# A change to a kernel

A Trainium2 kernel in Tile. Each change is traced through the code before it is run; then its result is given, and at the end why.

## The inputs

From the reference program:

~~~python
D_MODEL = 1024
BATCH = 1
SEQ = 1024
DEPTH = 1
CHUNK = 64
D_MIX = D_MODEL
D_HGRN = D_MIX // 2
D_CONV = D_MIX - D_HGRN
HGRN_HEAD_DIM = 128
HGRN_HEADS = D_HGRN // HGRN_HEAD_DIM
CONV_WIDTH = 3
CONV_GROUPS = 8
EPS = 1e-6
IN_COLS = 4 * D_HGRN + 4 * D_CONV
kernel_name = "hgrn2_shortconv_parallel_hybrid"
_drawn_inputs = setup_inputs
def setup_inputs(seed: int = 0) -> dict:
    key = jax.random.key(seed)
    ks = jax.random.split(key, 9)
    f32 = jnp.float32
    x = jax.random.normal(ks[0], (BATCH, SEQ, D_MODEL), f32)
    norm_gain = 1.0 + 0.02 * jax.random.normal(ks[1], (DEPTH, D_MODEL), f32)
    w_in = jax.random.normal(ks[2], (DEPTH, D_MODEL, IN_COLS), f32) * D_MODEL ** -0.5
    lb_logits = 1.0 + 0.1 * jax.random.normal(ks[3], (DEPTH + 1, D_HGRN), f32)
    conv_w = jax.random.normal(ks[4], (DEPTH, CONV_WIDTH, D_CONV), f32) * CONV_WIDTH ** -0.5
    hgrn_norm_gain = 1.0 + 0.02 * jax.random.normal(ks[5], (DEPTH, D_HGRN), f32)
    conv_norm_gain = 1.0 + 0.02 * jax.random.normal(ks[6], (DEPTH, D_CONV), f32)
    w_out = jax.random.normal(ks[7], (DEPTH, D_MIX, D_MODEL), f32) * D_MIX ** -0.5
    final_norm_gain = 1.0 + 0.02 * jax.random.normal(ks[8], (D_MODEL,), f32)
    return {"x": x, "norm_gain": norm_gain, "w_in": w_in, "lb_logits": lb_logits,
            "conv_w": conv_w, "hgrn_norm_gain": hgrn_norm_gain,
            "conv_norm_gain": conv_norm_gain, "w_out": w_out,
            "final_norm_gain": final_norm_gain}
def setup_inputs(seed=0):
    import zlib
    import numpy as np
    out = dict(_drawn_inputs(seed))
    spreads = {}
    factors = {}
    for name, (base, spread) in spreads.items():
        noise = np.random.default_rng([zlib.crc32(name.encode()), seed]).standard_normal(out[name].shape)
        drawn = base * np.exp(spread * noise) if base else spread * noise
        out[name] = __import__('jax').numpy.asarray(drawn.astype(out[name].dtype))
    for name, factor in factors.items():
        out[name] = (out[name] * factor).astype(out[name].dtype)
    return out
~~~

## The kernel

This version passes the check below. Parts that the changes do not touch are left out, as marked.

~~~python
import heapq
from contextlib import ExitStack
import concourse.bass as bass
import concourse.tile as tile
from concourse import mybir
from concourse.masks import make_identity
from concourse._compat import with_exitstack
F32 = mybir.dt.float32
F32R = mybir.dt.float32r
I32 = mybir.dt.int32
AF = mybir.ActivationFunctionType
ALU = mybir.AluOpType
PSUM = bass.MemoryType.PSUM
P = 128
D = 1024
S = 1024
NK = D // P
NT = S // P
W = 512
NH = 4
CH = 64
# ... lines 22 to 59 stand in the diff
    dram = ctx.enter_context(tc.tile_pool(name="dram", bufs=2, space=bass.MemoryType.DRAM))
# ... lines 61 to 69 stand in the diff
        return psa.tile([P, W], F32, tag=f"ps{i}", name=name)
    def f32(ap):
        return ap.bitcast(F32)
    XH = const.tile([P, 7, 4, W], F32R, name="XH")
    XL = const.tile([P, 7, 4, W], F32R, name="XL")
    rst = const.tile([P, NT], F32, name="rst")
    vo = const.tile([P, NT, W], F32, name="vo")
    mb = const.tile([P, 4, S], F32, name="mb")
    col = const.tile([P, NCOL], F32, name="col")
    epsc = const.tile([P, 1], F32, name="epsc")
    ones = const.tile([P, 1], F32, name="ones")
    zeros = const.tile([P, 1], F32, name="zeros")
    ident = const.tile([P, P], F32, name="ident")
    pa = [bank_a(t, f"pv{t}") for t in range(4)]
    V.memset(zeros, 0.0)
    V.memset(epsc, EPS)
    V.memset(ones, 1.0)
    for _ in range(NWARM):
        T.matmul(pa[3][:, :P], zeros.to_broadcast([P, P]), zeros.to_broadcast([P, P]), start=True, stop=True)
    make_identity(nc, ident)
    x0 = {}
    def x_at(hf, k):
        return x0[k] if hf == 0 else mb[:, k % 4, (k // 4) * W:(k // 4 + 1) * W]
    def v_parts(hf, k):
# ... lines 94 to 102 stand in the diff
        else:
            hi = hip.tile([P, W], F32R, tag="hi", name=f"wvh{k}")
            lo = lop.tile([P, W], F32R, tag="lo", name=f"wvl{k}")
        raw = rawp.tile([P, W], F32, tag="raw", name=f"wv{k}")
        nc.sync.dma_start(raw, wv[k])
        split(hi, lo, raw)
        wvs[k] = hi, lo
    V_ORDER = [range(NK), [4, 5, 6, 7, 0, 1, 2, 3]]
    def load_x(hf, k):
        if hf == 0:
            x0[k] = t512(f"x0_{k}")
        at = x_at(hf, k)
        hi, lo = v_parts(hf, k)
        g = col[:, C_NG + k:C_NG + k + 1]
        nc.sync.dma_start(at, xT[k, :, hf * W:(hf + 1) * W])
        if hf == 0 and k == 0:
            nc.sync.dma_start(col, cols)
        A.activation(hi, at, AF.Copy, scale=g)
        V.scalar_tensor_tensor(lo, at, g, f32(hi), op0=ALU.mult, op1=ALU.subtract)
    ssx = const.tile([P, 2, 4], F32, name="ssx")
    ssy = const.tile([P, 4], F32, name="ssy")
    def row_sum(t):
        xr = vo[:, 2 * t:2 * t + 2, :]
        nc.sync.dma_start(xr, x[t * P:(t + 1) * P, :].rearrange("p (a c) -> p a c", c=W))
# ... lines 127 to 154 stand in the diff
        (h0, k0), (h1, k1), (h2, k2), op = SUMS[which]
        eng.tensor_tensor(x_at(h0, k + k0), x_at(h1, k + k1), x_at(h2, k + k2), op=op)
    def split_sum(which, k):
        h0, k0 = SUMS[which][0]
        split(XH[:, which, k, :], XL[:, which, k, :], x_at(h0, k + k0))
    def v_mms(hf, tiles, k):
        xh, xl = v_parts(hf, k)
        wh, wl = wvs[k]
        for t, p_ in enumerate(tiles):
            c = slice(t * P, (t + 1) * P)
# ... lines 165 to 191 stand in the diff
                    channel_multiplier=-1)
    bones = const.tile([P, 2], F32, name="bones")
    G.memset(bones, 0.0)
    G.memset(bones[0:64, 0:1], 1.0 / 64)
    G.memset(bones[64:128, 1:2], 1.0 / 64)
    NS = 3
# ... lines 198 to 203 stand in the diff
    V.tensor_tensor(lbt[:, 1], l0, lbt[:, 0], op=ALU.subtract)
    V.tensor_tensor(lbt[:, 2], l1, lbt[:, 0], op=ALU.subtract)
    ex = const.tile([P, 2, NH], F32, name="ex")
    A.activation(ex, lbt[:, 1:3], AF.Exp)
    V.tensor_tensor(lbt[:, 3], ex[:, 0], ex[:, 1], op=ALU.add)
    V.reciprocal(lbt[:, 3], lbt[:, 3])
    lb = const.tile([P, NH], F32, name="lb")
# ... lines 211 to 330 stand in the diff
            n_ = f"{h}_{pr}"
            kp, qp = gates[hf][0][:, a * P:(a + 1) * P], qhs[hf][:, a * P:(a + 1) * P]
            psc = psb.tile([P, 2, P], F32, tag="ps", name=f"psc{n_}")
# ... lines 334 to 342 stand in the diff
            qp = qhs[hf][:, a * P:(a + 1) * P]
            vp = vo[:, pr, h * P:(h + 1) * P]
            sc, state = scbuf[(h * NT + pr) % NS], states.get(pr)
            po = psb.tile([P, 2, P], F32, tag="ps", name=f"po{n_}")
            if pr < NT - 1:
                T.matmul(po[:, 1], kts[pr], vp, start=True, stop=True)
# ... lines 349 to 410 stand in the diff
            pss = psb.tile([P, 2, 4], F32, tag="ps", name=f"pss{nm}")
# ... lines 412 to 554 stand in the diff
    jobs = [(0, g) for g in groups] + [(1, [t]) for t in range(NT)]
    xres, r0, r1 = {}, {}, {}
    ssl = const.tile([P, 1], F32, name="ssl")
    def out_mms(ps, slots, n, ks, c0=0, c1=W):
        for k in ks:
            hi, lo = wo[n, k]
            wh, wl = hi[:, c0:c1], lo[:, c0:c1]
            for p_, t in zip(ps, slots):
                p_ = p_[:, c0:c1]
                c = slice(t % 4 * P, (t % 4 + 1) * P)
                xh, xl = mixed(XH, k, t // 4)[:, c], mixed(XL, k, t // 4)[:, c]
                pe.mm(p_, xh, wh, start=(k == OUT_ORDER[0]), stop=False)
                pe.mm(p_, xh, wl, start=False, stop=False)
                pe.mm(p_, xl, wh, start=False, stop=(k == OUT_ORDER[-1]))
    def residual(i):
        if i < len(jobs):
            n, g = jobs[i]
            for t in g:
                xres[n, t] = t512(f"xo{n}_{t}")
                nc.sync.dma_start(xres[n, t], x[t * P:(t + 1) * P, n * W:(n + 1) * W])
    residual(0)
    residual(1)
# ... lines 577 to 582 stand in the diff
            ps = []
# ... lines 584 to 598 stand in the diff
                    if n == 0:
                        r0[t] = vo[:, t, :]
                    else:
                        r1[t] = t512(f"r1_{t}")
                r = (r0 if n == 0 else r1)[t][:, c0:c1]
                V.tensor_tensor(r, po[:, c0:c1], xr[:, c0:c1], op=ALU.add)
                A.activation(xr[:, c0:c1], r, AF.Square, accum_out=ssr[:, n, t:t + 1] if c0 == 0 else ssl)
                if n == 0:
                    G.tensor_tensor(r, r, gf[0], op=ALU.mult)
                elif last:
                    V.tensor_tensor(r, r, gf[1][:, c0:c1], op=ALU.mult)
# ... lines 610 to 614 left out
        y0, y1 = t512(f"y0_{t}", "keep"), t512(f"y1_{t}", "keep")
        V.tensor_tensor(rc, ssr[:, 0, t:t + 1], ssr[:, 1, t:t + 1], op=ALU.add)
        if last:
            V.tensor_scalar(rc, rc, 1.0 / D, EPS, op0=ALU.mult, op1=ALU.add)
            A.activation(rc, ssl, AF.Sqrt, bias=rc, scale=1.0 / D)
            V.reciprocal(rc, rc)
            V.tensor_scalar(y0, r0[t], rc, None, op0=ALU.mult)
            nc.sync.dma_start(ot[:, :W], y0)
            A.activation(y1[:, :W // 2], r1[t][:, :W // 2], AF.Copy, scale=rc)
            V.tensor_scalar(y1[:, W // 2:], r1[t][:, W // 2:], rc, None, op0=ALU.mult)
            nc.sync.dma_start(ot[:, W:], y1)
        else:
            A.activation(rc, rc, AF.Sqrt, bias=epsc, scale=1.0 / D)
            V.reciprocal(rc, rc)
            V.scalar_tensor_tensor(y1, r1[t], rc, gf[1], op0=ALU.mult, op1=ALU.mult)
            A.activation(y0, r0[t], AF.Copy, scale=rc)
# ... lines 631 to 634 left out
def _pack(inputs):
# ... lines 636 to 649 left out
    lb = np.asarray(inputs["lb_logits"]).reshape(2, NH, P).transpose(2, 0, 1).reshape(P, 2 * NH)
    cw = np.asarray(inputs["conv_w"])[0].reshape(3, 4, P).transpose(2, 1, 0).reshape(P, 12)
# ... lines 652 to 676 left out
~~~

## The check

Each version is built for the chip and then run in the instruction-level simulator with its race detector on. The run must end, and the outputs must be finite and agree with the reference within bounds. A version can fail by a data race, a semaphore race, a deadlock, NaN or inf, wrong values, a read of memory that it has not written, or a refusal by the build. The simulator fills memory that was never written with NaN and refuses most reads of bytes that still belong to an earlier tile. Tile gives a tile its slot at its first write; tiles of one tag take their slots in the order in which the code first writes them, while other ready work may be reordered; a deadlock over slots is found when the kernel is built.

## Change 1, to the kernel above

~~~diff
--- before.py
+++ after.py
@@ -22,38 +22,50 @@
 EPS = 1e-6
 NWARM = 8
 STEP = 18
-NLAG = 30
-AHEAD = 200
-TLAG = 6
+LEAD = 5
+NHL = 6
 C_NG, C_HLB, C_CW, C_CG, C_HG = 0, 8, 16, 28, 32
 NCOL = 36
 A11, A12, A22, S1, S2, S3, S4 = range(7)
 OPERAND = {"M1": (A11, "B11"), "M2": (A12, "B21"), "M3": (S4, "B22"), "M4": (A22, "T4"), "M5": (S1, "T1"),
            "M6": (S2, "T2"), "M7": (S3, "T3")}
 ORDER = ["M1", "M5", "M2", "M6", "M3", "M4", "M7"]
-ORDER0 = ["M1", "M2", "M5", "M4", "M6", "M3", "M7"]
+PLAIN = ["P5", "P6", "P7", "P8", "P1", "P2", "P3", "P4"]
+OPERAND.update({"P1": (A11, "B11"), "P2": (A12, "B21"), "P3": (A11, "B12"), "P4": (A12, "B22"), "P5": (S3, "B11"),
+                "P6": (S4, "B21"), "P7": (S3, "B12"), "P8": (S4, "B22")})
 class Stream:
     def __init__(self, nc):
-        self.T, self.n, self.heap, self.seq = nc.tensor, 0, [], 0
+        self.T, self.n, self.heap, self.work, self.seq = nc.tensor, 0, [], [], 0
     def mm(self, *args, **kw):
         self.T.matmul(*args, **kw)
         self.n += 1
+        self.due()
         if self.heap and self.heap[0][0] <= self.n:
             heapq.heappop(self.heap)[2]()
+            self.due()
+    def due(self):
+        while self.work and self.work[0][0] <= self.n:
+            heapq.heappop(self.work)[2]()
     def later(self, delay, fn):
         heapq.heappush(self.heap, (self.n + delay, self.seq, fn))
         self.seq += 1
+    def at(self, delay, *fns):
+        for fn in fns:
+            heapq.heappush(self.work, (self.n + delay, self.seq, fn))
+            self.seq += 1
     def flush(self):
-        while self.heap:
-            heapq.heappop(self.heap)[2]()
+        while self.heap or self.work:
+            q = min((q for q in (self.work, self.heap) if q), key=lambda q: q[0][0])
+            self.n = max(self.n, q[0][0])
+            heapq.heappop(q)[2]()
 @with_exitstack
 def hybrid_block(ctx: ExitStack, tc: tile.TileContext, xT, x, wv, wpair, wout, cols, fgain, out):
     nc = tc.nc
     A, V, G, T = nc.scalar, nc.vector, nc.gpsimd, nc.tensor
     const = ctx.enter_context(tc.tile_pool(name="const", bufs=1))
-    hip = ctx.enter_context(tc.tile_pool(name="hip", bufs=6))
-    lop = ctx.enter_context(tc.tile_pool(name="lop", bufs=6))
-    rawp = ctx.enter_context(tc.tile_pool(name="rawp", bufs=4))
+    hip = ctx.enter_context(tc.tile_pool(name="hip", bufs=NHL))
+    lop = ctx.enter_context(tc.tile_pool(name="lop", bufs=NHL))
+    rawp = ctx.enter_context(tc.tile_pool(name="rawp", bufs=6))
     tmp = ctx.enter_context(tc.tile_pool(name="tmp", bufs=8))
     qk = ctx.enter_context(tc.tile_pool(name="qk", bufs=2))
     sm = ctx.enter_context(tc.tile_pool(name="sm", bufs=2))
@@ -61,9 +73,9 @@
     psa = ctx.enter_context(tc.tile_pool(name="psa", bufs=1, space=PSUM))
     psb = ctx.enter_context(tc.tile_pool(name="psb", bufs=2, space=PSUM))
     pst = ctx.enter_context(tc.tile_pool(name="pst", bufs=2, space=PSUM))
-    ctx.enter_context(tc.manual_schedule(engines={mybir.EngineType.PE, mybir.EngineType.SP}))
+    ctx.enter_context(tc.manual_schedule(engines={mybir.EngineType.PE, mybir.EngineType.SP, mybir.EngineType.Activation, mybir.EngineType.DVE, mybir.EngineType.Pool}))
     pe = Stream(nc)
-    BUFS = {"tmp": 8, "keep": 4, "cn": 3}
+    BUFS = {"tmp": 8, "keep": 3, "cn": 3}
     def t512(name, tag="tmp"):
         return tmp.tile([P, W], F32, tag=tag, name=name, bufs=BUFS[tag])
     def bank_a(i, name):
@@ -94,9 +106,9 @@
         b = ((S2, S1), (S3, S4))[hf][k // 4]
         return XH[:, b, k % 4, :], XL[:, b, k % 4, :]
     wvs = {}
-    def split(hi, lo, src, eng=V):
+    def split(hi, lo, src):
         A.copy(hi, src)
-        eng.tensor_tensor(lo, src, f32(hi), op=ALU.subtract)
+        V.tensor_tensor(lo, src, f32(hi), op=ALU.subtract)
     def load_wv(k):
         if k < 4:
             hi, lo = XH[:, A22, k, :], XL[:, A22, k, :]
@@ -127,28 +139,25 @@
         A.activation(xr, xr, AF.Square, accum_out=ssx[:, 0, t:t + 1])
     def half_row_sum(i):
         t, a = divmod(i, 2)
-        xr = t512(f"xr{i}", "keep" if i < 4 else "cn") if i < 7 else qk.tile([P, W], F32, tag="kh", name="xr7")
+        xr = t512(f"xr{i}", "keep" if i < 3 else "cn") if i < 6 else qk.tile([P, W], F32, tag="kh", name=f"xr{i}")
         nc.sync.dma_start(xr, x[(4 + t) * P:(5 + t) * P, a * W:(a + 1) * W])
         A.activation(xr, xr, AF.Square, accum_out=(ssy if a else ssx[:, 1])[:, t:t + 1])
     def stats(hf):
         r = rst[:, 4 * hf:4 * hf + 4]
-        with tc.high_priority(AHEAD):
-            if hf == 1:
-                V.tensor_tensor(ssx[:, 1], ssx[:, 1], ssy, op=ALU.add)
-            A.activation(r, ssx[:, hf], AF.Sqrt, bias=epsc, scale=1.0 / D)
-            V.reciprocal(r, r)
-    def normalise(hf):
-        pr = pst.tile([P, W], F32, tag="t", name=f"pr{hf}")
+        if hf == 1:
+            V.tensor_tensor(ssx[:, 1], ssx[:, 1], ssy, op=ALU.add)
+        A.activation(r, ssx[:, hf], AF.Sqrt, bias=epsc, scale=1.0 / D)
+        V.reciprocal(r, r)
+    prs = {}
+    def spread(hf):
+        prs[hf] = pst.tile([P, W], F32, tag="t", name=f"pr{hf}")
         for t in range(4):
-            T.transpose(pr[:, t * P:(t + 1) * P], rst[:, 4 * hf + t:4 * hf + t + 1].to_broadcast([P, P]), ident)
-        for k in (0, 4, 1, 5, 2, 6, 3, 7):
-            at = x_at(hf, k)
-            with tc.high_priority(AHEAD):
-                V.scalar_tensor_tensor(at, at, col[:, C_NG + k:C_NG + k + 1], pr, op0=ALU.mult, op1=ALU.mult)
-    def split_a(b, eng, ks=range(4)):
-        for k in ks:
-            at = x_at(*{A11: (0, k), A12: (0, k + 4), A22: (1, k + 4)}[b])
-            split(XH[:, b, k, :], XL[:, b, k, :], at, eng)
+            T.transpose(prs[hf][:, t * P:(t + 1) * P], rst[:, 4 * hf + t:4 * hf + t + 1].to_broadcast([P, P]), ident)
+    def normalise(hf, k):
+        at = x_at(hf, k)
+        V.scalar_tensor_tensor(at, at, col[:, C_NG + k:C_NG + k + 1], prs[hf], op0=ALU.mult, op1=ALU.mult)
+    def split_a(b, k, fn=split):
+        fn(XH[:, b, k, :], XL[:, b, k, :], x_at(*{A11: (0, k), A12: (0, k + 4), A22: (1, k + 4)}[b]))
     SUMS = {S3: ((0, 0), (0, 0), (1, 0), ALU.subtract), S1: ((1, 0), (1, 0), (1, 4), ALU.add),
             S2: ((1, 4), (1, 4), (0, 0), ALU.subtract), S4: ((0, 4), (0, 4), (1, 4), ALU.subtract)}
     def x_sum(which, k, eng):
@@ -165,27 +174,8 @@
             pe.mm(p_, xh[:, c], wh, start=(k == V_ORDER[hf][0]), stop=False)
             pe.mm(p_, xh[:, c], wl, start=False, stop=False)
             pe.mm(p_, xl[:, c], wh, start=False, stop=(k == V_ORDER[hf][-1]))
-    def v_out(hf, tiles):
-        for t, p_ in enumerate(tiles):
-            with tc.high_priority(AHEAD):
-                A.activation(vo[:, 4 * hf + t, :], p_, AF.Copy, scale=rst[:, 4 * hf + t:4 * hf + t + 1])
-    pe.later(7 * 12 + 6, lambda: normalise(0))
-    for k in range(NK):
-        load_wv(k)
-        load_x(0, k)
-        if 2 <= k < 6:
-            row_sum(k - 2)
-        if k == NK - 1:
-            stats(0)
-        v_mms(0, pa, k)
-    for i, k in enumerate(V_ORDER[1]):
-        load_x(1, k)
-        if 1 <= i < 5:
-            half_row_sum(2 * i - 2)
-            half_row_sum(2 * i - 1)
-    stats(1)
-    pe.later(24, lambda: normalise(1))
-    pb = [psb.tile([P, W], F32, tag="ps", name=f"pv{t}") for t in range(4, 6)]
+    def v_out(hf, t, p_):
+        A.activation(vo[:, 4 * hf + t, :], p_, AF.Copy, scale=rst[:, 4 * hf + t:4 * hf + t + 1])
     mask = const.tile([P, P], F32, name="mask")
     G.memset(mask, 1.0)
     G.affine_select(out=mask, in_=mask, pattern=[[1, P]], compare_op=ALU.is_ge, fill=0.0, base=0,
@@ -198,6 +188,20 @@
     scbuf = [const.tile([P, P], F32, name=f"sc{i}") for i in range(NS)]
     for s_ in scbuf:
         G.memset(s_, 0.0)
+    pe.later(7 * 12 + 6, lambda: spread(0))
+    for k in range(NK):
+        load_wv(k)
+        load_x(0, k)
+        if 2 <= k < 6:
+            row_sum(k - 2)
+        if k == 6:
+            stats(0)
+        if k == NK - 1:
+            load_x(1, V_ORDER[1][0])
+            load_x(1, V_ORDER[1][1])
+            half_row_sum(0)
+            half_row_sum(1)
+        v_mms(0, pa, k)
     lbt = const.tile([P, 4, NH], F32, name="lbt")
     l0, l1 = col[:, C_HLB:C_HLB + NH], col[:, C_HLB + NH:C_HLB + 2 * NH]
     V.tensor_tensor(lbt[:, 0], l0, l1, op=ALU.max)
@@ -211,120 +215,141 @@
     V.tensor_tensor(lb, ex[:, 0], lbt[:, 3], op=ALU.mult)
     oml = const.tile([P, NH], F32, name="oml")
     V.tensor_scalar(oml, lb, -1.0, 1.0, op0=ALU.mult, op1=ALU.add)
-    noml = const.tile([P, NH], F32, name="noml")
-    V.tensor_scalar(noml, oml, -1.0, None, op0=ALU.mult)
     npair = wpair.shape[0]
-    wops = {}
-    def prep(n):
-        b = {}
-        for name, i in (("b11", 0), ("b12", 1), ("b21", 3), ("b22", 2)):
-            b[name] = rawp.tile([P, W], F32, tag="raw", name=f"{name}_{n}")
-            nc.sync.dma_start(b[name], wpair[n, i])
-        ops = {}
-        def part(name, src):
-            hi = hip.tile([P, W], F32R, tag="hi", name=f"h{name}_{n}")
-            lo = lop.tile([P, W], F32R, tag="lo", name=f"l{name}_{n}")
-            split(hi, lo, src)
-            ops[name] = hi, lo
-        def diff(name, a, b_):
-            t = pst.tile([P, W], F32, tag="t", name=f"{name}_{n}")
-            V.tensor_tensor(t, a, b_, op=ALU.subtract)
-            return t
-        t = {}
-        def operand(name):
-            if name not in t:
-                t[name] = {
-                    "T1": lambda: diff("t1", b["b12"], b["b11"]),
-                    "T2": lambda: diff("t2", b["b22"], operand("T1")),
-                    "T3": lambda: diff("t3", b["b22"], b["b12"]),
-                    "T4": lambda: diff("t4", b["b21"], operand("T2")),
-                }.get(name, lambda: b[name.lower()])()
-            return t[name]
-        for step in ORDER0 if n == 0 else ORDER:
-            part(OPERAND[step][1], operand(OPERAND[step][1]))
-        wops[n] = ops
-    def product(ps, a, w, first):
+    products = [(0, m) for m in PLAIN] + [(n, m) for n in range(1, npair) for m in ORDER]
+    raws, sums, ops = {}, {}, {}
+    def fetch(n, *names):
+        for name in names:
+            raws.setdefault(n, {})[name] = rawp.tile([P, W], F32, tag="raw", name=f"{name}_{n}")
+            nc.sync.dma_start(raws[n][name], wpair[n, ("B11", "B12", "B22", "B21").index(name)])
+    def t_sum(n, name):
+        b = raws[n]
+        x, y = {"T1": ("B12", "B11"), "T2": ("B22", "T1"), "T3": ("B22", "B12"), "T4": ("B21", "T2")}[name]
+        sums[n, name] = pst.tile([P, W], F32, tag="t", name=f"{name}_{n}")
+        V.tensor_tensor(sums[n, name], b[x], b[y] if y in b else sums[n, y], op=ALU.subtract)
+    def split_w(g):
+        n, step = products[g]
+        name = OPERAND[step][1]
+        src = raws[n][name] if name in raws[n] else sums[n, name]
+        hi = hip.tile([P, W], F32R, tag="hi", name=f"h{name}_{n}")
+        lo = lop.tile([P, W], F32R, tag="lo", name=f"l{name}_{n}")
+        A.copy(hi, src)
+        pe.at(4, lambda: V.tensor_tensor(lo, src, f32(hi), op=ALU.subtract))
+        ops[n, name] = hi, lo
+    def prepare(g):
+        if g >= len(products):
+            return
+        n, step = products[g]
+        if n == 0:
+            return
+        name = OPERAND[step][1]
+        if name[0] == "T" and (n, name) not in sums:
+            if name == "T4" and (n, "T2") not in sums:
+                t_sum(n, "T2")
+            t_sum(n, name)
+        pe.at(3, lambda: split_w(g))
+        if n + 1 < npair and step in ("M6", "M7"):
+            some = {"M6": ("B11", "B12", "B21"), "M7": ("B22",)}[step]
+            pe.at(4, lambda: fetch(n + 1, *[b for b in some if b not in raws.get(n + 1, {})]))
+    def product(ps, a, w, first, last=True, resumed=False):
         wh_, wl_ = w
-        more = {} if first else {"skip_group_check": True}
+        more = {} if not resumed else {"skip_group_check": True}
         for k in range(4):
             c = slice(k * P, (k + 1) * P)
             pe.mm(ps, wh_[:, c], XH[:, a, k, :], start=(first and k == 0), stop=False, **more)
             pe.mm(ps, wh_[:, c], XL[:, a, k, :], start=False, stop=False, **more)
-            pe.mm(ps, wl_[:, c], XH[:, a, k, :], start=False, stop=(k == 3), **more)
-    free = [2, 0, 3, 1]
-    def pair(n, c11, c12, c22, c21, mid=None):
-        ops = wops.pop(n)
-        ib, id_, ia, ie = free
-        free[:] = [ia, id_, ie, ib]
-        def keep(name, ps):
-            t = t512(f"{name}_{n}", "keep")
-            with tc.high_priority(AHEAD):
-                A.copy(t, ps)
-            return t
-        banks = {key: bank_a(i, f"p{key}_{n}") for key, i in (("b", ib), ("d", id_), ("a", ia), ("e", ie))}
-        kept = {}
-        for i, step in enumerate(ORDER0 if n == 0 else ORDER):
-            key, first, name = {"M1": ("b", True, "m1"), "M2": ("a", True, None), "M3": ("d", False, None),
-                                "M4": ("e", True, "m4"), "M5": ("d", True, "m5"), "M6": ("b", False, "u2"),
-                                "M7": ("b", False, None)}[step]
-            ps = banks[key]
-            product(ps, OPERAND[step][0], ops[OPERAND[step][1]], first)
-            if name is not None:
-                kept[name] = keep(name, ps)
-            if step == "M2":
-                c11(ps, kept["m1"])
-            elif step == "M3":
-                c12(ps, kept["u2"])
-            elif step == "M7":
-                c22(ps, kept["m5"])
-                c21(ps, kept["m4"])
-            if i == 2 and n + 1 < npair:
-                prep(n + 1)
-            if step == "M6" and mid is not None:
-                mid()
+            pe.mm(ps, wl_[:, c], XH[:, a, k, :], start=False, stop=(last and k == 3), **more)
+    def bank_b(name):
+        return psb.tile([P, W], F32, tag="ps", name=name)
+    where = {}
+    order = [2, 3, 0, 1]
+    for n in range(1, npair):
+        where[n] = dict(zip("bdae", order))
+        order = [order[2], order[1], order[3], order[0]]
+    banks, kept = {}, {}
+    def keep(name, n, ps):
+        kept[n, name] = t512(f"{name}_{n}", "keep")
+        A.copy(kept[n, name], ps)
+    def run(g, handlers):
+        n, step = products[g]
+        c11, c12, c22, c21 = handlers
+        if n == 0:
+            i = int(step[1])
+            if i % 2:
+                banks[0, "p"] = bank_a({1: 0, 3: 1, 5: 2, 7: 3}[i], f"p{i}_0")
+            ps = banks[0, "p"]
+            prepare(g + LEAD)
+            product(ps, OPERAND[step][0], ops[0, OPERAND[step][1]], i % 2 == 1, i % 2 == 0)
+            if i % 2 == 0:
+                {2: c11, 4: c12, 6: c21, 8: c22}[i](ps, None if i < 5 else rs1)
+            return
+        key = {"M1": "b", "M2": "a", "M3": "d", "M4": "e", "M5": "d", "M6": "b", "M7": "b"}[step]
+        first = step in ("M1", "M2", "M4", "M5")
+        if first:
+            i = where[n][key]
+            banks[n, key] = bank_a(i, f"p{key}_{n}")
+        ps = banks[n, key]
+        prepare(g + LEAD)
+        product(ps, OPERAND[step][0], ops.pop((n, OPERAND[step][1])), first, resumed=not first)
+        if step in ("M1", "M4", "M5", "M6"):
+            keep({"M1": "m1", "M4": "m4", "M5": "m5", "M6": "u2"}[step], n, ps)
+        elif step == "M2":
+            c11(ps, kept.pop((n, "m1")))
+        elif step == "M3":
+            c12(ps, kept.pop((n, "u2")))
+        else:
+            c22(ps, kept.pop((n, "m5")))
+            c21(ps, kept.pop((n, "m4")))
     def add(out_, ps, t):
-        V.tensor_tensor(out_, ps, t, op=ALU.add)
-    def head(h, n):
+        if t is None:
+            A.copy(out_, ps)
+        else:
+            V.tensor_tensor(out_, ps, t, op=ALU.mult if t is rs1 else ALU.add)
+    def head(h):
         gates = [None, None]
         gts = sm.tile([P, NT, 2], F32, tag="gt", name=f"gt{h}")
-        qhs = [qk.tile([P, W], F32, tag="qh", name=f"qh{h}_{hf}") for hf in range(2)]
-        lbc, omc, nomc = lb[:, h:h + 1], oml[:, h:h + 1], noml[:, h:h + 1]
+        qhs = [None, None]
+        lbc, omc = lb[:, h:h + 1], oml[:, h:h + 1]
         def forget(hf):
+            lag = (44, 116)[hf] if h == 0 else 0
             def on(ps, t):
                 nm = f"{h}_{hf}"
-                s_ = t512(f"f{nm}")
+                s_ = t512(f"f{nm}", "cn" if h == 0 else "tmp")
                 add(s_, ps, t)
-                A.activation(s_, s_, AF.Sigmoid)
                 kh = qk.tile([P, W], F32, tag="kh", name=f"kh{nm}")
-                A.activation(kh, s_, AF.Identity, scale=nomc, bias=omc)
-                A.activation(s_, s_, AF.Identity, scale=omc, bias=lbc)
-                e = t512(f"e{nm}")
-                for c0 in range(0, W, CH):
-                    V.tensor_tensor_scan(e[:, c0:c0 + CH], s_[:, c0:c0 + CH], zeros.to_broadcast([P, CH]), 1.0, op0=ALU.mult,
-                                         op1=ALU.add)
-                ei = t512(f"ei{nm}")
-                for c0 in range(0, W, W // 4):
-                    V.reciprocal(ei[:, c0:c0 + W // 4], e[:, c0:c0 + W // 4])
+                pe.at(lag + 4, lambda: A.activation(s_, s_, AF.Sigmoid),
+                      lambda: A.activation(s_, s_, AF.Identity, scale=omc, bias=lbc))
+                pe.at(lag + 16, lambda: A.activation(kh, s_, AF.Identity, scale=-1.0, bias=ones))
+                pe.at(lag + 20, lambda: decays(s_, kh, nm))
+            def decays(s_, kh, nm):
+                e, ei = t512(f"e{nm}"), t512(f"ei{nm}")
                 ev = e.rearrange("p (a b c) -> p a b c", b=2, c=CH)
                 eiv = ei.rearrange("p (a b c) -> p a b c", b=2, c=CH)
+                khv = kh.rearrange("p (a b c) -> p a b c", b=2, c=CH)
                 gt = gts[:, 4 * hf:4 * hf + 4]
-                A.copy(gt, ev[:, :, :, CH - 1])
-                G.tensor_tensor(kh, kh, ei, op=ALU.mult)
-                khv = kh.rearrange("p (a b c) -> p a b c", b=2, c=CH)
-                G.tensor_tensor(khv[:, :, 0, :], khv[:, :, 0, :], gt[:, :, 0:1].to_broadcast([P, 4, CH]), op=ALU.mult)
-                G.tensor_tensor(ev[:, :, 0, :], ev[:, :, 0, :], eiv[:, :, 0, CH - 1:CH].to_broadcast([P, 4, CH]),
-                                op=ALU.mult)
                 gates[hf] = kh, e
+                def scan(c0):
+                    V.tensor_tensor_scan(e[:, c0:c0 + CH], s_[:, c0:c0 + CH], zeros.to_broadcast([P, CH]), 1.0,
+                                         op0=ALU.mult, op1=ALU.add)
+                for i in range(8):
+                    pe.at(i, lambda i=i: scan(i * CH))
+                pe.at(10, lambda: A.copy(gt, ev[:, :, :, CH - 1]))
+                for i in range(4):
+                    pe.at(9 + 5 * i, lambda c0=i * P: V.reciprocal(ei[:, c0:c0 + P], e[:, c0:c0 + P]))
+                pe.at(27, lambda: G.tensor_tensor(kh, kh, ei, op=ALU.mult),
+                      lambda: G.tensor_tensor(ev[:, :, 0, :], ev[:, :, 0, :],
+                                              eiv[:, :, 0, CH - 1:CH].to_broadcast([P, 4, CH]), op=ALU.mult),
+                      lambda: G.tensor_tensor(khv[:, :, 0, :], khv[:, :, 0, :],
+                                              gt[:, :, 0:1].to_broadcast([P, 4, CH]), op=ALU.mult))
             return on
         def query(hf):
+            lag = (82, 154)[hf] if h == 0 else (38, 62)[hf]
             def on(ps, t):
+                qhs[hf] = qk.tile([P, W], F32, tag="qh", name=f"qh{h}_{hf}")
                 add(qhs[hf], ps, t)
+                pe.at(lag, lambda: V.tensor_tensor(qhs[hf], qhs[hf], gates[hf][1], op=ALU.mult))
             return on
-        pair(n, forget(0), query(0), query(1), forget(1))
-        for hf in range(2):
-            V.tensor_tensor(qhs[hf], qhs[hf], gates[hf][1], op=ALU.mult)
         gg = sm.tile([P, NT - 1], F32, tag="gg", name=f"gg{h}")
-        V.tensor_tensor(gg, gts[:, 0:NT - 1, 1], gts[:, 1:NT, 0], op=ALU.mult)
         kts, states, decayed = {}, {}, {}
         def scores(pr):
             hf, a = divmod(pr, 4)
@@ -334,9 +359,8 @@
             T.matmul(psc[:, 0], kp, qp, start=True, stop=True)
             T.transpose(psc[:, 1], kp, ident)
             kts[pr] = sm.tile([P, P], F32, tag="kt", name=f"kt{n_}", bufs=3)
-            with tc.high_priority(AHEAD):
-                A.copy(kts[pr], psc[:, 1])
-                V.copy_predicated(scbuf[(h * NT + pr) % NS], mask.bitcast(I32), psc[:, 0])
+            pe.at(2, lambda: A.copy(kts[pr], psc[:, 1]),
+                  lambda: V.copy_predicated(scbuf[(h * NT + pr) % NS], mask.bitcast(I32), psc[:, 0]))
         def combine(pr):
             hf, a = divmod(pr, 4)
             n_ = f"{h}_{pr}"
@@ -349,62 +373,79 @@
             if state is not None:
                 T.matmul(po[:, 0], qp, state, start=True, stop=False)
             T.matmul(po[:, 0], sc, vp, start=(state is None), stop=True)
-            if pr < NT - 1:
-                st = sm.tile([P, P], F32, tag="state", name=f"st{n_}")
-                g = gg[:, pr:pr + 1]
-                with tc.high_priority(AHEAD):
+            def after():
+                if pr == 0:
+                    V.tensor_tensor(gg[:, 0:3], gts[:, 0:3, 1], gts[:, 1:4, 0], op=ALU.mult)
+                if pr == 2:
+                    V.tensor_tensor(gg[:, 3:], gts[:, 3:NT - 1, 1], gts[:, 4:NT, 0], op=ALU.mult)
+                if pr < NT - 1:
+                    st = sm.tile([P, P], F32, tag="state", name=f"st{n_}")
+                    g = gg[:, pr:pr + 1]
                     if state is None:
                         V.tensor_scalar(st, po[:, 1], g, None, op0=ALU.mult)
                     else:
                         V.scalar_tensor_tensor(st, po[:, 1], g, decayed[pr], op0=ALU.mult, op1=ALU.add)
-                states[pr + 1] = st
+                    states[pr + 1] = st
+                A.copy(vp, po[:, 0])
+                A.activation(po[:, 0], po[:, 0], AF.Square, accum_out=ssa[:, h, pr:pr + 1])
+            def decay():
+                decayed[pr + 1] = sm.tile([P, P], F32, tag="dec", name=f"dec{n_}")
+                A.activation(decayed[pr + 1], states[pr + 1], AF.Copy, scale=gg[:, pr + 1:pr + 2])
+            pe.at(2, after)
+            if pr < NT - 1:
                 if pr < NT - 2:
-                    decayed[pr + 1] = sm.tile([P, P], F32, tag="dec", name=f"dec{n_}")
-                    A.activation(decayed[pr + 1], st, AF.Copy, scale=gg[:, pr + 1:pr + 2])
-            A.copy(vp, po[:, 0])
-            sq = sm.tile([P, P], F32, tag="sq", name=f"sq{n_}", bufs=1)
-            A.activation(sq, po[:, 0], AF.Square, accum_out=ssa[:, h, pr:pr + 1])
-            if pr < NT - 1:
-                pe.later(STEP if pr else STEP + 8, lambda: combine(pr + 1))
-                if pr < NT - 2:
+                    pe.at(6, decay)
                     pe.later(1, lambda: scores(pr + 2))
+                pe.later(STEP, lambda: combine(pr + 1))
             else:
-                head_norm(h)
-        pe.later(20, lambda: scores(0))
-        pe.later(30, lambda: scores(1))
-        pe.later(50, lambda: combine(0))
+                pe.at(8, lambda: head_norm(h))
+        def start():
+            pe.later(0, lambda: scores(0))
+            pe.later(8, lambda: scores(1))
+            pe.later(STEP + 4, lambda: combine(0))
+        return (forget(0), query(0), query(1), forget(1)), start
     ssa = const.tile([P, NH, NT], F32, name="ssa")
     def head_norm(h):
         s = ssa[:, h, :]
         A.activation(s, s, AF.Sqrt, bias=epsc, scale=1.0 / P)
-        V.reciprocal(s, s)
-        for hf in range(2):
+        pe.at(3, lambda: V.reciprocal(s, s))
+        def scale(hf):
             ov = vo[:, 4 * hf:4 * hf + 4, h * P:(h + 1) * P]
             G.tensor_tensor(ov, ov, s[:, 4 * hf:4 * hf + 4].unsqueeze(2).to_broadcast([P, 4, P]), op=ALU.mult)
+        pe.at(8, lambda: scale(0))
+        pe.at(16, lambda: scale(1))
     def conv_y(j, hf):
         return mb[:, j, hf * W:(hf + 1) * W]
-    def conv_in(j, n):
+    def conv_in(j):
         cw = [col[:, C_CW + 3 * j + i:C_CW + 3 * j + i + 1] for i in range(3)]
-        us = [t512(f"us{j}_{hf}") for hf in range(2)]
+        us = [None, None]
+        cs = [None, None]
+        def tap(hf, i):
+            y, cu = conv_y(j, hf), us[hf]
+            V.scalar_tensor_tensor(y[:, i:], cu[:, :W - i], cw[2 - i], y[:, i:], op0=ALU.mult, op1=ALU.add)
+            if hf == 1:
+                V.scalar_tensor_tensor(y[:, :i], us[0][:, W - i:], cw[2 - i], y[:, :i], op0=ALU.mult, op1=ALU.add)
         def conv(hf):
-            y, cu = conv_y(j, hf), us[hf]
-            A.activation(y, cu, AF.Copy, scale=cw[2])
-            for i in (1, 2):
-                V.scalar_tensor_tensor(y[:, i:], cu[:, :W - i], cw[2 - i], y[:, i:], op0=ALU.mult, op1=ALU.add)
+            pe.at(3, lambda: V.tensor_tensor(us[hf], us[hf], cs[hf], op=ALU.mult))
+            pe.at(7, lambda: A.activation(conv_y(j, hf), us[hf], AF.Copy, scale=cw[2]))
+            pe.at(14, lambda: tap(hf, 1))
+            pe.at(20, lambda: tap(hf, 2))
+        def on_u(hf):
+            def on(ps, t):
+                us[hf] = t512(f"us{j}_{hf}")
+                add(us[hf], ps, t)
                 if hf == 1:
-                    V.scalar_tensor_tensor(y[:, :i], us[0][:, W - i:], cw[2 - i], y[:, :i], op0=ALU.mult, op1=ALU.add)
-        c1 = t512(f"c{j}_1")
-        def on_c0(ps, t):
-            c0 = t512(f"c{j}_0")
-            add(c0, ps, t)
-            V.tensor_tensor(us[0], us[0], c0, op=ALU.mult)
-            conv(0)
-        def on_u1(ps, t):
-            add(us[1], ps, t)
-            V.tensor_tensor(us[1], us[1], c1, op=ALU.mult)
-        pair(n, lambda ps, t: add(us[0], ps, t), on_c0, lambda ps, t: add(c1, ps, t), on_u1)
-        conv(1)
-    def conv_out(j, n):
+                    conv(1)
+            return on
+        def on_c(hf):
+            def on(ps, t):
+                cs[hf] = t512(f"c{j}_{hf}")
+                add(cs[hf], ps, t)
+                if hf == 0:
+                    conv(0)
+            return on
+        return on_u(0), on_c(0), on_c(1), on_u(1)
+    def conv_out(j):
         cg = col[:, C_CG + j:C_CG + j + 1]
         def norm(hf, sq):
             nm = f"{j}_{hf}"
@@ -412,143 +453,156 @@
             for t in range(4):
                 T.matmul(pss[:, :, t], sq[:, t * P:(t + 1) * P], bones, start=True, stop=True)
             r2 = sm.tile([P, 2, 4], F32, tag="r2", name=f"r2{nm}")
-            A.activation(r2, pss, AF.Sqrt, bias=epsc, scale=1.0)
-            V.reciprocal(r2, r2)
+            pe.at(3, lambda: A.activation(r2, pss, AF.Sqrt, bias=epsc, scale=1.0))
+            pe.at(12, lambda: V.reciprocal(r2, r2))
             def to_rows():
                 prr = psb.tile([2 * 4, P], F32, tag="ps", name=f"prr{nm}")
                 T.transpose(prr, r2.rearrange("p g t -> p (g t)"), ident)
                 rr = sm.tile([2 * 4, P], F32, tag="rr", name=f"rr{nm}", bufs=1)
-                A.copy(rr, prr)
-                pe.later(8, lambda: store(rr))
+                pe.at(2, lambda: A.copy(rr, prr))
+                pe.at(9, lambda: store(rr))
             def store(rr):
                 rows = dram.tile([2 * 4, P], F32, tag="rows", name=f"rows{nm}")
                 nc.sync.dma_start(rows, rr)
-                pe.later(16, lambda: load(rows))
+                pe.at(22, lambda: load(rows))
             def load(rows):
                 rs2 = t512(f"rs2{nm}", "cn")
                 for g in range(2):
                     nc.sync.dma_start(rs2[g * 64:(g + 1) * 64, :],
                                       rows[g * 4:(g + 1) * 4].rearrange("t p -> (t p)").partition_broadcast(64))
-                pe.later(16, lambda: scale(rs2))
+                pe.at(28, lambda: scale(rs2))
             def scale(rs2):
                 y = conv_y(j, hf)
                 V.scalar_tensor_tensor(y, y, cg, rs2, op0=ALU.mult, op1=ALU.mult)
-            pe.later(14, to_rows)
+            pe.later(24, to_rows)
         def on_b(hf):
             def on(ps, t):
-                nm = f"{j}_{hf}"
                 y = conv_y(j, hf)
-                b = t512(f"b{nm}", "cn")
+                b = t512(f"b{j}_{hf}", "cn")
                 add(b, ps, t)
-                V.tensor_tensor(y, y, b, op=ALU.mult)
-                A.activation(b, y, AF.Square)
-                pe.later(NLAG, lambda: norm(hf, b))
+                pe.at(4, lambda: V.tensor_tensor(y, y, b, op=ALU.mult))
+                pe.at(9, lambda: A.activation(b, y, AF.Square))
+                pe.later(26, lambda: norm(hf, b))
             return on
         def on_z(hf):
             def on(ps, t):
-                nm = f"{j}_{hf}"
                 y = conv_y(j, hf)
-                z = t512(f"z{nm}")
+                z, sg = t512(f"z{j}_{hf}"), t512(f"sg{j}_{hf}")
                 add(z, ps, t)
-                sg = t512(f"sg{nm}")
-                A.activation(sg, z, AF.Sigmoid)
-                G.tensor_tensor(z, z, sg, op=ALU.mult)
-                zs[hf] = z
-                if hf == 0:
-                    G.tensor_tensor(y, y, z, op=ALU.mult)
+                pe.at(4, lambda: A.activation(sg, z, AF.Sigmoid))
+                pe.at(10, lambda: G.tensor_tensor(z, z, sg, op=ALU.mult))
+                pe.at(16, lambda: G.tensor_tensor(y, y, z, op=ALU.mult))
             return on
-        zs = [None, None]
-        def on_b1(ps, t):
-            on_b(1)(ps, t)
-            y = conv_y(j, 1)
-            G.tensor_tensor(y, y, zs[1], op=ALU.mult)
-        pair(n, on_b(0), on_z(0), on_z(1), on_b1)
+        return on_b(0), on_z(0), on_z(1), on_b(1)
     place = {4: (A11, 0), 5: (A11, 2), 6: (A12, 0), 7: (A12, 2), 0: (S2, 0), 1: (S2, 2), 2: (S1, 0), 3: (S1, 2)}
     def mixed(part, k, hf):
         b, u = place[k]
         return part[:, b, u + hf, :]
-    def conv_split():
-        for k in range(4, 8):
-            for hf in range(2):
-                hi = mixed(XH, k, hf)
-                A.copy(hi, conv_y(k - 4, hf))
-                V.tensor_tensor(mixed(XL, k, hf), conv_y(k - 4, hf), f32(hi), op=ALU.subtract)
-    def gate_a(i, n, mid=None):
-        todo = []
+    def put(k, hf, src):
+        hi = mixed(XH, k, hf)
+        A.copy(hi, src)
+        pe.at(4, lambda: V.tensor_tensor(mixed(XL, k, hf), src, f32(hi), op=ALU.subtract))
+    gated = {}
+    def gate_a(i):
         def on(j, hf):
             def on_(ps, t):
                 z = t512(f"za{j}_{hf}")
                 sg = qk.tile([P, W], F32, tag="kh", name=f"sga{j}_{hf}")
                 add(z, ps, t)
-                A.activation(sg, z, AF.Sigmoid)
-                G.tensor_tensor(z, z, sg, op=ALU.mult)
+                pe.at(4, lambda: A.activation(sg, z, AF.Sigmoid))
+                pe.at(10, lambda: G.tensor_tensor(z, z, sg, op=ALU.mult))
+                gated[j, hf] = z
                 def channels():
-                    pt = psb.tile([P, W], F32, tag="ps", name=f"pt{j}_{hf}")
+                    pt = bank_b(f"pt{j}_{hf}")
                     for t_ in range(4):
                         T.transpose(pt[:, t_ * P:(t_ + 1) * P], vo[:, 4 * hf + t_, j * P:(j + 1) * P], ident)
-                    V.scalar_tensor_tensor(z, pt, col[:, C_HG + j:C_HG + j + 1], z, op0=ALU.mult, op1=ALU.mult)
-                    todo.append((j, hf, z))
-                pe.later(1, channels)
+                    pe.at(3, lambda: V.scalar_tensor_tensor(z, pt, col[:, C_HG + j:C_HG + j + 1], z, op0=ALU.mult,
+                                                            op1=ALU.mult))
+                pe.later(18, channels)
             return on_
-        pair(n, on(2 * i, 0), on(2 * i + 1, 0), on(2 * i + 1, 1), on(2 * i, 1), mid)
-        return todo
-    def a_split(todo):
-        for j, hf, z in todo:
-            hi = mixed(XH, j, hf)
-            A.copy(hi, z)
-            V.tensor_tensor(mixed(XL, j, hf), z, f32(hi), op=ALU.subtract)
-    v_out(0, pa)
-    tiles = pb + [bank_a(0, "pv6"), bank_a(1, "pv7")]
-    for i, k in enumerate(V_ORDER[1]):
+        return on(2 * i, 0), on(2 * i + 1, 0), on(2 * i + 1, 1), on(2 * i, 1)
+    tiles = [bank_b("pv4"), bank_b("pv5"), bank_a(0, "pv6"), bank_a(1, "pv7")]
+    rs1 = t512("rs1", "keep")
+    pe.later(62, lambda: spread(1))
+    pe.at(66, lambda: A.copy(rs1, prs[1]))
+    first = ("B11", "B21", "B12", "B22")
+    L = lambda k: lambda: load_x(1, k)
+    N = lambda hf, *ks: [lambda k=k: normalise(hf, k) for k in ks]
+    B = lambda b, *ks: [lambda k=k: split_a(b, k) for k in ks]
+    X = lambda s, *ks: [lambda k=k: x_sum(s, k, V) for k in ks]
+    XS = lambda s, *ks: [lambda k=k: split_sum(s, k) for k in ks]
+    O = lambda hf, *ts: [lambda t=t: v_out(hf, t, (pa, tiles)[hf][t]) for t in ts]
+    H = lambda *js: [lambda i=i: half_row_sum(i) for i in js]
+    SW = lambda g: [lambda: split_w(g)]
+    work = {
+        0: O(0, 0, 1) + N(0, 0) + [L(6)] + O(0, 2) + N(0, 1) + O(0, 3) + H(2, 3) + N(0, 2),
+        1: [L(7)] + N(0, 3, 4) + H(4, 5) + N(0, 5) + B(A11, 0),
+        2: [L(0), lambda: fetch(0, *first)] + H(6, 7) + N(0, 6, 7) + B(A11, 1),
+        3: [L(1)] + B(A11, 2, 3) + [lambda: stats(1)] + B(A12, 0),
+        4: [L(2)] + SW(0) + B(A12, 1, 2),
+        5: [L(3)] + SW(1) + B(A12, 3),
+        6: N(1, 0, 4) + SW(2) + N(1, 1, 5),
+        7: N(1, 2, 6) + SW(3) + N(1, 3, 7),
+        8: X(S3, 0) + O(1, 0, 1) + X(S1, 0) + B(A22, 0) + O(1, 2, 3) + X(S3, 1) + [lambda: fetch(1, *first)],
+        9: X(S1, 1) + B(A22, 1) + XS(S1, 0) + X(S3, 2),
+        10: X(S1, 2) + B(A22, 2) + XS(S1, 1),
+        11: X(S3, 3) + X(S1, 3) + B(A22, 3),
+        12: XS(S3, 0, 1) + X(S2, 0),
+        13: XS(S3, 2, 3) + X(S2, 1) + XS(S1, 2),
+        14: XS(S1, 3) + X(S2, 2, 3),
+        15: XS(S2, 0, 1),
+        16: XS(S2, 2, 3) + X(S4, 0, 1),
+        17: X(S4, 2, 3) + XS(S4, 0),
+        18: XS(S4, 1, 2, 3),
+    }
+    for i, todo in work.items():
+        for j, fn in enumerate(todo):
+            pe.at(12 * i + j * 10 // len(todo), fn)
+    for k in V_ORDER[1]:
         v_mms(1, tiles, k)
-        if i == 0:
-            split_a(A11, V)
-        if i == 2:
-            prep(0)
-            split_a(A12, G)
-        if i == 3:
-            for k_ in range(4):
-                x_sum(S3, k_, V)
-                x_sum(S1, k_, V)
-                split_sum(S1, k_)
-        if i >= 4:
-            split_a(A22, G, [k])
-    v_out(1, tiles)
-    for k in range(4):
-        x_sum(S2, k, V)
-        split_sum(S2, k)
-        x_sum(S4, k, V)
-        split_sum(S4, k)
-    for k in range(4):
-        split_sum(S3, k)
     wo = {}
     OUT_ORDER = [4, 5, 6, 7, 0, 1, 2, 3]
     def load_out(n, k):
         i = OUT_ORDER.index(k)
         if n == 1:
             hi, lo = [part[:, (S3, A22)[i // 4], i % 4, :] for part in (XH, XL)]
-        elif i >= 5:
-            hi, lo = [part[:, S4, i - 5, :] for part in (XH, XL)]
+        elif i >= NHL:
+            hi, lo = [part[:, S4, i - NHL, :] for part in (XH, XL)]
         else:
             hi = hip.tile([P, W], F32R, tag="hi", name=f"woh{k}")
             lo = lop.tile([P, W], F32R, tag="lo", name=f"wol{k}")
         raw = rawp.tile([P, W], F32, tag="raw", name=f"wo{n}_{k}")
         nc.sync.dma_start(raw, wout[n, k])
-        split(hi, lo, raw)
         wo[n, k] = hi, lo
+        def go():
+            A.copy(hi, raw)
+            pe.at(3, lambda: V.tensor_tensor(lo, raw, f32(hi), op=ALU.subtract))
+        return go
+    tasks = []
     for h in range(NH):
-        head(h, 3 * h)
-        conv_in(h, 3 * h + 1)
-        conv_out(h, 3 * h + 2)
-    first = gate_a(0, 12)
-    def mid():
-        conv_split()
-        a_split(first)
-        for k in OUT_ORDER[:5]:
-            load_out(0, k)
-    second = gate_a(1, 13, mid)
-    for k in OUT_ORDER[5:]:
-        load_out(0, k)
+        tasks += [head(h), (conv_in(h), None), (conv_out(h), None)]
+    tasks += [(gate_a(0), None), (gate_a(1), None)]
+    for g, (n, step) in enumerate(products):
+        if n == npair - 1:
+            i = ORDER.index(step)
+            if i == 1:
+                for k in (4, 5):
+                    put(k, 0, conv_y(k - 4, 0))
+            if i == 3:
+                for k in (6, 7):
+                    put(k, 0, conv_y(k - 4, 0))
+            if i == 4:
+                for k in (0, 1):
+                    pe.at(4 + 4 * k, lambda k=k: put(k, 0, gated[k, 0]))
+            if i == 6:
+                pe.at(6, lambda: put(2, 0, gated[2, 0]))
+            if i >= 2:
+                pe.at(2, load_out(0, OUT_ORDER[i - 2]))
+        run(g, tasks[n][0])
+        if step == "M7" and n % 3 == 0 and 0 < n < 3 * NH:
+            pe.at(32, tasks[n][1])
+        if n == 0 and step == "P4":
+            pe.at(86, tasks[0][1])
     ssr = const.tile([P, 2, NT], F32, name="ssr")
     rf = const.tile([P, NT], F32, name="rf")
     groups = [[0, 1]] + [[t] for t in range(2, NT)]
@@ -577,6 +631,16 @@
     gf = [qk.tile([P, W], F32, tag="qh", name=f"gf{n}") for n in range(2)]
     for n in range(2):
         nc.sync.dma_start(gf[n], fgain[n * W:(n + 1) * W].partition_broadcast(P))
+    for i in range(5, NK):
+        pe.at(2 + 6 * (i - 5), load_out(0, OUT_ORDER[i]))
+    pe.at(5, lambda: put(3, 0, gated[3, 0]))
+    for i, k in enumerate((4, 5, 6, 7)):
+        pe.at(20 + 6 * i, lambda k=k: put(k, 1, conv_y(k - 4, 1)))
+    for i, k in enumerate((0, 1, 3, 2)):
+        pe.at(44 + 6 * i, lambda k=k: put(k, 1, gated[k, 1]))
+    for i in range(NK):
+        pe.at(80 + 12 * i, lambda k=OUT_ORDER[i]: load_out(1, k)())
+    free = list(order)
     for i, (n, g) in enumerate(jobs):
         last = i == len(jobs) - 1
         for c0, c1 in [(0, W // 2), (W // 2, W)] if last else [(0, W)]:
@@ -584,15 +648,7 @@
             for t in g:
                 ps.append(bank_a(free[0], f"po{n}_{t}_{c0}"))
                 free.append(free.pop(0))
-            if i == 0:
-                out_mms(ps, g, n, OUT_ORDER[:6])
-                pe.flush()
-                a_split(second)
-                for k in range(NK):
-                    load_out(1, OUT_ORDER[k])
-                out_mms(ps, g, n, OUT_ORDER[6:])
-            else:
-                out_mms(ps, g, n, OUT_ORDER, c0, c1)
+            out_mms(ps, g, n, OUT_ORDER, c0, c1)
             for t, po in zip(g, ps):
                 xr = xres[n, t]
                 if c0 == 0:
~~~

### Trace

1. The diff, hunk by hunk.
 - Constants: `LEAD`, `NHL`, the `PLAIN` order P5..P8, P1..P4. `Stream` gains `work`, `at`, `due`.
 - `rawp` 4→6, "keep" 4→3; `manual_schedule` now covers all five engines.
 - `half_row_sum` takes 3 keep, 3 cn and 2 kh tiles; `spread` and `normalise` are separated.
 - `v_out`, the first loop and the mask memsets move; `noml` goes.
 - `prep`/`pair` become `fetch`, `t_sum`, `split_w`, `prepare`, `run`. Pair 0 becomes eight plain products, of which P5..P8 are scaled by `rs1`.
 - `head`, `conv_in`, `conv_out`, `gate_a` return handlers that delay work by matmul count; `sq` goes.
 - A `work` table, then the product loop, then output work placed with `pe.at`.

2. Ordering. Tile derives waits from code order, so a read emitted before its write would see old bytes. The question for each `pe.at` is whether it is emitted before its reader. `due()` runs after every `pe.mm` matmul, so a job at delay d (1 or more) fires no later than the d-th following `pe.mm` matmul. The heap pops at most one entry per `pe.mm` matmul.

3. V phase, hf=0: 8 trips of 12 matmuls. `spread(0)` is due at 90 of 96. `stats(0)` at k=6 follows the `row_sum` calls at k=2..5, all four columns. Count 0 below is the start of the second V phase.

4. Second phase, trip i at 12i. Trip 0 uses k=4 and trip 1 k=5, both loaded at k=7 of the first loop. Trip 2 uses k=6 (`L(6)` in work 0), trip 4 uses k=0 (work 2), trip 7 uses k=3 (work 5). Half rows end in work 2 and `stats(1)` is in work 3. `spread(1)` pops at 62 and `rs1` is copied at 66. `N(1,...)` starts at 72. Each producer precedes its reader.

5. Does P5 at 96 read XH[S3] before the S3 sum is split at 144? `v_parts` with hf=1 returns S3 and S4, so they hold gain-scaled, unnormalised x for hf=1. `"P5": (S3, "B11")` wants exactly that, and `add` multiplies by `rs1`. P5..P8 cover 96..144; `XS(S3)` comes at 144 and `XS(S4)` at 204. The overwrites come after the reads and Tile tracks them. C21 = P5+P6 goes to `forget(1)` and C22 = P7+P8 to `query(1)`, matching the handler tuple.

6. Sums in place. Work 8 does `X(S3,0)` before `X(S1,0)`; S3,1 is in 8 with S1,1 in 9; S3,2 in 9 with S1,2 in 10; S3,3 precedes S1,3 in 11. S2 = A22 − (A11 − A21) in 12..14 follows the A22 splits in 8..11. XH[A22] held `wv` 0..3, whose last matmul is before 96. S4 is split by 226; n=1 M3 starts at 240. This closes.

7. hi/lo slots, 6 of each. Four `wv` tiles plus SW(0), SW(1) make 6; SW(2) in work 6 takes one freed by the `wv` 4 matmuls of trip 0. In pair 0, run(4) holds four B operands plus products 8 and 9: six. run(5) adds 10 after B11's last use in P1. Steady state is g..g+5, six. In the last pair `load_out` starts at i=2, where `prepare` stops; M7 holds one plus five. Index 5 comes after M7, and 6 and 7 go to S4.

8. raw, 6. fetch(0) takes 4. fetch(1) at 96 needs two slots freed by SW(0..3), whose lo ends by about 96; even if the DMA waits, those reads depend on nothing behind it. fetch(2) takes two free slots and B11_1, whose readers are already emitted; B22_2 follows T4 and T3. The "t" tag holds two: T4 needs T1 released, whose readers T2 and the split come earlier.

9. tmp, 8. Of the eight x0 tiles, the last four live until S4 is split at 226. Pair 0 puts `f` in "cn", and its `e`/`ei` first write at 232. `us0_0` arrives at 228. Then us0, e0, ei0, c0, e1, ei1, with c0 freed at 255 and ei0 at 259: below eight. At the end, five za tiles are live beside `residual(0)` and `residual(1)`, three tiles: exactly eight, and the earlier za releases are already emitted. keep: m1, m5, then u2 after M2 frees m1, then m4; at most 3 suffice.

10. Head timing. Pair 0: kh hf0 ends at 259, query hf0 multiplies at 274, start at 278. For hf1: e at 283, query at 298; scores(4) at about 337. Later heads, from the pair's start: hf0 done 98, start 116; hf1 query 146, scores(4) 175. `gg` 0..2 is written at pr=0, the rest at pr=2, before decay reads gg[3]. `gts` and `gg` for all heads are created early, but a slot is taken at first write.

11. psb holds two tiles. Could pss, po and psc be open together, with psc emitted before the pss read? Then TensorE waits on a ScalarE read that needs only pss, and nothing ahead of it in the ScalarE stream needs psc. That is a stall, not a cycle.

12. Operand legality. The Square now writes `po[:, 0]`, fp32 in PSUM, which the Trainium skill's PSUM page allows for ScalarE. That page allows one PSUM tensor input per VectorE instruction: T2 and T4 read one PSUM tile and one raw SBUF tile, and `rs1` is in SBUF. GpSimd touches only SBUF.

13. Output. Puts into A11, A12, S2, S1 follow M1, M2, M6, M5. k=3 hf0 is put at 5 and 9, and read at matmul 42. wo index 7's lo is at 17. hf1 puts end by 66; tile 4 starts at 96. wo n=1 ends at 167; its first use is at 192. Removing `pe.flush()` leaves nothing due late. conv_y(3,1) is scaled 109 after the start of pair 12, in pair 13.

14. Space, bytes per partition: XH, XL, vo, mb 147456; hip, lop, raw 36864; tmp 28672; qk 8192; sum 221184. Small const about 3360, sm about 4400. Total about 228950 against 229376 for 224 KiB. The Trainium skill's SBUF page gives about 208 KiB after descriptor scratch, but the earlier version sums to about 227450 and builds, so that reserve is not taken here. It fits by a few hundred bytes at most; unseen tail lines could add little.

15. Weighing. No stale read, cycle or wrong algebra was found. The riskiest new access is P5..P8 reading S3/S4, closed by `v_parts` and by `XS(S3)` sitting at step 12. The remaining exposure is the narrow SBUF margin and the tight slot counts. The forecast is a pass.

Verdict before the run: it passes the check (chance of passing: 77 in 100).

### Result

The version passed the check.

## Why change 1 passed

A near version deadlocked:

~~~text
DeadlockException: Deadlock detected!
Tile B22_5_1476 (needed by I-1477, InstDMACopy from kernel.py::224) is waiting for a slot of tag 'raw' of pool 'rawp' (bufs=6); all of that tag's slots are held by B11_5_1360, B12_4_1089, B12_5_1362, B21_4_1091, B21_5_1364, B22_4_1199.
Tile qh1_1_1420 (needed by I-1421, InstTensorTensor from kernel.py::307) is waiting for a slot of tag 'qh' of pool 'qk' (bufs=2); all of that tag's slots are held by qh0_1_647, qh1_0_1340.
Tile po0_6_1508 (needed by I-1509, InstMatmult from kernel.py::372) is waiting for a slot of tag 'ps' of pool 'psb' (bufs=2); all of that tag's slots are held by po0_5_1444, psc0_7_1449.
[cut]
~~~

From that version to this one (the hunks that bear on the fault; 2 others are left out):

~~~diff
--- before.py
+++ after.py
@@ -312,5 +312,5 @@
         lbc, omc = lb[:, h:h + 1], oml[:, h:h + 1]
         def forget(hf):
-            lag = (110, 154)[hf] if h == 0 else 0
+            lag = (44, 116)[hf] if h == 0 else 0
             def on(ps, t):
                 nm = f"{h}_{hf}"
@@ -344,5 +344,5 @@
             return on
         def query(hf):
-            lag = (130, 174)[hf] if h == 0 else (38, 62)[hf]
+            lag = (82, 154)[hf] if h == 0 else (38, 62)[hf]
             def on(ps, t):
                 qhs[hf] = qk.tile([P, W], F32, tag="qh", name=f"qh{h}_{hf}")
@@ -548,13 +548,11 @@
         10: X(S1, 2) + B(A22, 2) + XS(S1, 1),
         11: X(S3, 3) + X(S1, 3) + B(A22, 3),
-        12: XS(S1, 2, 3) + X(S2, 0),
-        13: X(S2, 1, 2, 3) + XS(S2, 0),
-        14: XS(S2, 1, 2),
-        15: XS(S2, 3) + X(S4, 0, 1),
-        16: X(S4, 2, 3),
-        17: XS(S4, 0, 1),
-        18: XS(S4, 2, 3),
-        19: XS(S3, 0, 1),
-        20: XS(S3, 2, 3),
+        12: XS(S3, 0, 1) + X(S2, 0),
+        13: XS(S3, 2, 3) + X(S2, 1) + XS(S1, 2),
+        14: XS(S1, 3) + X(S2, 2, 3),
+        15: XS(S2, 0, 1),
+        16: XS(S2, 2, 3) + X(S4, 0, 1),
+        17: X(S4, 2, 3) + XS(S4, 0),
+        18: XS(S4, 1, 2, 3),
     }
     for i, todo in work.items():
@@ -605,5 +603,5 @@
             pe.at(32, tasks[n][1])
         if n == 0 and step == "P4":
-            pe.at(150, tasks[0][1])
+            pe.at(86, tasks[0][1])
     ssr = const.tile([P, 2, NT], F32, name="ssr")
     rf = const.tile([P, NT], F32, name="rf")
~~~

The place that the message shows is tag `qh` (`bufs=2`). Head 1's `qh1_1` reuses `qh0_1`'s slot, so `combine(7)` of head 0, its last reader, must depend on nothing issued behind `query(1)` of head 1, which issuing it first gives here. With every engine in `manual_schedule`, each engine keeps code order.

Counting from the second V phase, pair 0 ends at 192. `pe.at(86, tasks[0][1])` starts head 0 at 278, `combine(0)` falls due at 300 and, at `STEP` 18, `combine(7)` at about 426. Pair 3 starts at 360 and writes `qh1_1` after M7, at 444. About 18 matmuls remain.

The near version's `pe.at(150, ...)` gives 342, 364 and 490, so `qh1_1` is issued first. Its message fits: I-1421 waits on `qh0_1`. `po0_5`, due at 454, is likely read on VectorE behind I-1421, so `po0_6` gets no slot and `combine(7)` stays behind it on TensorE: a cycle. The `raw` wait is likely a consequence.

The shorter lags keep the gates ready for the earlier start. Splitting S3 from 144 instead of 228 frees `x0` slots by 222, before `e` is written at 232. The rule, slot at first write in code order, comes from the message and the stated check.

On a chip. No chip run of this version is shown, and a pass in the simulator leaves that open.

The trace in hindsight. The forecast was right, but no step tested the `qh` slots. Step 10 had the deciding times, "start at 278", and stopped at stale reads, before `combine(7)` (426) against `qh1_1` (444).
- Step 5: "`XS(S4)` comes at 204"; its first split is at 210.
- Step 8: "fetch(1) at 96"; it is the ninth of nine entries, so 104.
- Step 9: "S4 is split at 226"; the last split is at 222.

Step 11's "a stall, not a cycle" was asserted from ScalarE alone, without the VectorE order that closed the near version's cycle. Step 14's "reserve is not taken" was sound: the earlier version's large tiles alone take 219136 bytes, more than 208 KiB, and it built. Its exact total rested on unseen lines. The pass settles the build, space and slot doubts.

To carry over. When all engines are issued in code order and work is delayed by matmul counts, compute for each small tag the count of the old tile's last reader and of the new tile's first write. The reader must come first, or neither be issued behind the waiting write on its engine nor depend on that write or on anything issued behind it, across neighbouring heads too.
